# A change to a kernel

A Trainium2 kernel in raw Bass. Each change is traced through the code before it is run; then its result is given, and at the end why.

## The inputs

From the reference program:

~~~python
D_MODEL = 1024
BATCH = 1
SEQ = 128
DEPTH = 1
DEC_BATCH = 1
DEC_SEQ = 128
PAST_LEN = 128
GRID_W = 64
POOL_WIDTH = 512
POOL_GROUPS = 4
POOL_GROUP_DIM = POOL_WIDTH // POOL_GROUPS
POOL_WINDOWS = (2, 4, 8, 16)
RWKV_WIDTH = 512
RWKV_HEAD_SIZE = 64
RWKV_HEADS = RWKV_WIDTH // RWKV_HEAD_SIZE
DECAY_LORA = 64
AAA_LORA = 64
GATE_LORA = 128
N_EXPERTS = 32
TOP_K = 4
D_FF = 1024
SWIGLU_ALPHA = 1.702
SWIGLU_LIMIT = 7.0
RMS_EPS = 1e-6
GN_EPS = 1e-5 * RWKV_HEAD_SIZE
N_MOD = 6
OFF_R = POOL_WIDTH
OFF_MERGE = OFF_R + 3 * RWKV_WIDTH + 2 * DECAY_LORA + 2 * AAA_LORA + GATE_LORA
IN_COLS = OFF_MERGE + 2 * D_MODEL
SHIFT_COLS = OFF_MERGE - OFF_R
kernel_name = "pool_birwkv7_moe_prefix_dit"
~~~

The reference program's inputs, by name, type and shape:

~~~text
x_prompt: float32 [1, 128, 1024]
x_sample: float32 [1, 128, 1024]
state_fwd: float32 [1, 1, 8, 64, 64]
state_bwd: float32 [1, 1, 8, 64, 64]
c: float32 [1, 1024]
c_ctx: float32 [1024]
w_mod: float32 [1, 1024, 6144]
b_mod: float32 [1, 6144]
norm_mix_w: float32 [1, 1024]
w_in: float32 [1, 1024, 4480]
b_merge: float32 [1, 2048]
pool_w: float32 [1, 4, 128, 128]
pool_scale: float32 [1, 512]
w_pool_out: float32 [1, 512, 1024]
shift_mu: float32 [1, 1920]
decay_w0: float32 [1, 2, 512]
decay_w2: float32 [1, 2, 64, 512]
iclr_a0: float32 [1, 2, 512]
iclr_a2: float32 [1, 2, 64, 512]
gate_w2: float32 [1, 128, 512]
k_k: float32 [1, 512]
k_a: float32 [1, 512]
r_k: float32 [1, 8, 64]
ln_x_w: float32 [1, 512]
ln_x_b: float32 [1, 512]
w_rwkv_out: float32 [1, 512, 1024]
w_o: float32 [1, 1024, 1024]
norm_ffn_w: float32 [1, 1024]
router_w: float32 [1, 1024, 32]
router_b: float32 [1, 32]
expert_w_gu: float32 [1, 32, 1024, 2048]
expert_b_gu: float32 [1, 32, 2048]
expert_w_down: float32 [1, 32, 1024, 1024]
expert_b_down: float32 [1, 32, 1024]
norm_final_w: float32 [1024]
~~~

## The kernel

This version passes the check below. Parts that the changes do not touch are left out, as marked.

~~~python
import concourse.bass as bass
from concourse import mybir
from contextlib import ExitStack
F32 = mybir.dt.float32
I32 = mybir.dt.int32
U32 = mybir.dt.uint32
ALU = mybir.AluOpType
ACT = mybir.ActivationFunctionType
AX = mybir.AxisListType
P = 128
D = 1024
T = 128
NS = 2
TT = NS * T
KT = D // P
# ... lines 16 to 24 left out
NE = 32
FF = 1024
SLOTS = 64
# ... lines 28 to 34 left out
RING = 12
FRING = 8
CW = 2048
GU_UNITS = 4
DN_UNITS = 2
NU = GU_UNITS + DN_UNITS
ONCE = {9: (2, 3), 22: (4, 5)}
FIRST, SECOND = ONCE
# ... lines 43 to 45 left out
MW = D // MG
ORDER = [12, 13, 14, 4, 5, 6, 7, 0, 1, 2, 3, 8, 9, 10, 11]
POS = {t: n for n, t in enumerate(ORDER)}
def front_chunks():
    out, at = [], {}
    def add(kind, i, slot):
        if kind == "A":
            out.append(("w_mod", D * (i // MC), D, 2 * (i % MC), slot, ("moda_mm", i + 1)))
        elif kind == "B":
            out.append(("w_mod", D * (2 + i // MC), D, 2 * (i % MC), slot, ("modb_mm", i + 1)))
# ... lines 56 to 90 left out
NF = len(CHUNKS)
# ... lines 92 to 98 left out
FRONT_USES = [sum(slot_of(c) == s for c in range(NF)) for s in range(RING)]
def trunk_kernel(nc, A, O, scratch):
    ctx = ExitStack()
    sems = {}
    def S(name):
        if name not in sems:
            sems[name] = ctx.enter_context(nc.semaphore(name))
        return sems[name]
    def sb(name, shape, dt=F32):
        return ctx.enter_context(nc.sbuf_tensor(name, shape, dt))
    ring = sb("ring", [P, RING, CW])
# ... lines 110 to 136 left out
    epsr = sb("epsr", [P, 1])
# ... lines 138 to 143 left out
    x = sb("x", [P, NS, D])
    stat = sb("stat", [P, 8])
    hnT = sb("hnT", [P, KT, TT])
# ... lines 147 to 186 left out
    mt6 = hnT[:].rearrange("p k t -> p (k t)").rearrange("p (s d i t) -> p s d i t", s=NS, d=2, i=2 * NT)
    s0p = hnT[:, 0:4, :].rearrange("p k t -> p (k t)").rearrange("p (i h v) -> p i h v", i=2 * NT, h=2)
# ... lines 189 to 212 left out
    gt2 = [spare[:], poolw[:].rearrange("p g t -> p (g t)")]
# ... lines 214 to 223 left out
    actT = pmT[:].rearrange("p c t -> p (c t)")[:, 512:1024].rearrange("p (j h s) -> p j h s", j=4, h=2)
    ysb = [kk[:].rearrange("p c t -> p (c t)")[:, 0:512], raw[:].rearrange("p c t -> p (c t)")[:, 512:1024]]
    combT = kk[:, 3, :].rearrange("p (s t) -> p s t", s=NS)
    pwt = kk[:].rearrange("p c t -> p (c t)")[:, 512:768].rearrange("p (i t) -> p i t", i=NS)
    p2 = vt[:, 0, 0:256].rearrange("p (i s) -> p i s", i=NS)
    pw = vt[:, 0, 256:512].rearrange("p (i s) -> p i s", i=NS)
    sele = vt[:, 1, 0:SLOTS]
    lg = sb("lg", [P, NS, NE])
    top8 = sb("top8", [P, NS, 8])
    idx8 = sb("idx8", [P, NS, 8], U32)
    idxf = sb("idxf", [P, NS, 8])
    tw = sb("tw", [P, NS, 4])
    twn = sb("twn", [P, NS, 4])
    sel = sb("sel", [P, NS, NE])
    comb = sb("comb", [P, NS, NE])
    tick = sb("tick", [P, 1])
    rank = sb("rank", [P, NS, NE])
    cst = vt[:, 1, SLOTS:SLOTS + NS * NE].rearrange("p (s e) -> p s e", s=NS)
    gf = gate[:].rearrange("p c t -> p (c t)")
    oh4 = gf[:, 512:768].rearrange("p (s j e) -> p s j e", s=NS, j=4)
    cw4 = gf[:, 768:1024].rearrange("p (s j e) -> p s j e", s=NS, j=4)
    cnt = sb("cnt", [NE, 8])
    fl = sb("fl", [NE, 3])
    posc = sb("posc", [NE, 3])
    oh16 = sb("oh16", [NE, 3, EXTRA])
    e16 = sb("e16", [NE, 2, EXTRA])
    item = sb("item", [1, ITEMS + 1], I32)
    base = sb("base", [P, ITEMS])
    fstat = sb("fstat", [P, 4])
    more = sb("more", [P, 2, CW])
    msf, x1f, prf, xf = (a[:].rearrange(r) for a, r in ((kt_, "p d s c t -> p (d s c t)"), (hnT, "p k t -> p (k t)"),
                                                        (pr, "p c t -> p (c t)"), (x, "p s c -> p (s c)")))
    once = {2: ((area[:, 1024:2048], area[:, 2048:3072]), (x1f[:, 0:1024], x1f[:, 1024:2048])),
# ... lines 257 to 263 stand in the diff
        return ring[:, slot_of(c), 0:rt * n].rearrange("p (k n) -> p k n", k=rt)
    def arrived(eng, c):
        eng.wait_ge(S(f"slot{slot_of(c)}_full"), 16 * USE[c])
    rwv = {n: A[n] for n in ("w_in", "w_mod", "w_pool_out", "w_rwkv_out", "w_o")}
    def unit_bank(u):
        return banks[2 + u % 2][:, 0:TT]
    MODA_BANK = (5, 7)
    CUM_BANK = (4, 5, 6, 7, 4, 5, 4, 5)
    U_BANK = ((4, 5), (6, 7), (4, 5), (6, 7))
    UNITS = [u for r in range(4) for u in (("R", r), ("X", r))] + [("M", m) for m in range(16)]
    AFTER = {n: i + 1 for names in (
        ("prmT", "xnT", "prbT", "pcnt", "gate0", "gate1", "s0", "norm", "inorm", "vt0", "vt1", "rk", "pooled", "mixed"),
        ("grow", "mean", "var", "istd", "shift", "shiftb", "logits", "rank", "sums", "pos", "list")) for i, n in enumerate(names)}
    DONE = {n: i + 1 for i, n in enumerate(("shift", "rws", "sqsum", "r2", "sel", "top", "extra", "e16", "comb", "combT", "items"))}
    IDENT, MASKS, LISTS = 1, 2, 3
    block = ctx.enter_context(nc.Block())
    @block.sync
    def _(sp):
        sp.dma_start(x[:, 0, :], A["x_prompt"][0]).then_inc(S("x_in"), 16)
        sp.dma_start(x[:, 1, :], A["x_sample"][0]).then_inc(S("x_in"), 16)
        def rows(dst, at, ap, n, s):
            sp.dma_start(dst[at:at + n, :], ap).then_inc(S(s), 16)
        def r128(ap):
            return ap.rearrange("(n p) -> n p", p=P)
        rows(rows_a, 0, r128(A["c_ctx"]), 8, "rows_a_in")
        rows(rows_a, 8, r128(A["c"][0]), 8, "rows_a_in")
        rows(rows_a, 16, r128(A["b_mod"][0]), 48, "rows_a_in")
        rows(rows_a, 64, r128(A["norm_mix_w"][0]), 8, "rows_a_in")
        rows(rows_a, 72, r128(A["norm_ffn_w"][0]), 8, "rows_a_in")
        rows(rows_a, 80, r128(A["b_merge"][0]), 16, "rows_a_in")
# ... lines 294 to 334 left out
        def unit_src(e, u):
            if u < GU_UNITS:
                return A["expert_w_gu"][0][bass.ds(e, 1), 2 * P * u:2 * P * (u + 1), :].rearrange("o (p i) n -> p (o i n)", i=2)
            r = 4 * P * (u - GU_UNITS)
# ... lines 339 to 344 left out
        def once_half(u, i):
            src = unit_src(FIRST if u in ONCE[FIRST] else SECOND, u)
# ... lines 347 to 387 left out
        sp.wait_ge(S("late_mm"), AFTER["sums"])
        once_half(3, 1)
        def expert(it, e):
            for u in range(NU):
                sp.wait_ge(S("chunk_used"), it * NU + (u + 1 - NU))
                expert_unit(e, u)
        def after(e, units, of):
            for u in units:
                sp.wait_ge(S("chunk_used"), NU * e + u + 1)
                expert_unit(of, u)
        def around(e):
            others = [u for u in range(NU) if u not in ONCE[e]]
            after(e - 1, others, e)
            after(e - 1, ONCE[e], e + 1)
            after(e, others, e + 1)
        with sp.Fori(1, FIRST) as it:
            expert(it, it)
        around(FIRST)
        with sp.Fori(FIRST + 2, SECOND) as it:
            expert(it, it)
        around(SECOND)
        with sp.Fori(SECOND + 2, NE - 1) as it:
            expert(it, it)
        sp.wait_ge(S("late_dve"), DONE["items"])
        n_items = sp.value_load(item[0:1, ITEMS:ITEMS + 1], min_val=NE, max_val=NE + EXTRA)
        with sp.Fori(NE - 1, n_items) as it:
            expert(it, sp.value_load(item[0:1, bass.ds(it, 1)], min_val=0, max_val=NE - 1))
# ... lines 415 to 419 left out
    def _(pool):
# ... lines 421 to 443 left out
        step(g.memset(epsr[:], RMS_EPS))
# ... lines 445 to 454 left out
        for h in range(2):
            r = slice(h * HS, (h + 1) * HS)
# ... lines 457 to 467 left out
        step(g.iota(iotai[:], [[0, 2], [1, SLOTS]], base=0, channel_multiplier=0))
# ... lines 469 to 474 left out
        signal(g.tensor_scalar(thr3[:], iota2[:, 0:3], float(SLOTS), float(SLOTS), ALU.mult, ALU.add), "consts_ready", LISTS)
# ... lines 476 to 495 left out
        for h in range(2):
            r = slice(h * HS, (h + 1) * HS)
            signal(g.tensor_copy(s0p[r, :, h, :], s0t[r, :, :]), "s0p_ready", h + 1)
        pool.wait_ge(S("y_mm"), 2)
        for s in range(NS):
            pool.dma_start(gbc[:, s, :], scratch[0, s:s + 1, :].to_broadcast([P, D])).then_inc(S("gbc_in"), 16)
        for s in range(NS):
            pool.dma_start(scale2[:, s, :], scratch[2, s:s + 1, :].to_broadcast([P, D])).then_inc(S("mod_in"), 16)
        for s in range(NS):
            pool.dma_start(shift2[s], scratch[3, s:s + 1, :].to_broadcast([P, D])).then_inc(S("mod_in"), 16)
        for h in range(2):
            pool.dma_start(gt2[1][h * SLOTS:(h + 1) * SLOTS, :],
                           scratch[1, 1:2, h * 512:(h + 1) * 512].to_broadcast([SLOTS, 512])).then_inc(S("gt2_in"), 16)
# ... lines 509 to 511 left out
        for h in range(2):
            pool.dma_start(gt2[0][h * SLOTS:(h + 1) * SLOTS, :],
                           scratch[1, 0:1, h * 512:(h + 1) * 512].to_broadcast([SLOTS, 512])).then_inc(S("gt2_in"), 16)
# ... lines 515 to 519 left out
    def _(pe):
        mm = nc.tensor.matmul
# ... lines 522 to 569 left out
        def merge_tile(m):
# ... lines 571 to 573 left out
            for k in range(KT):
                last = mm(o, ring_in(c)[:, k, (m % 2) * P:(m % 2 + 1) * P], hnT[:, k, :], start=(k == 0), stop=(k == KT - 1))
# ... lines 576 to 581 left out
        def proj(n):
# ... lines 583 to 591 left out
            for i in range(KT):
# ... lines 593 to 595 left out
                last = mm(banks[n % 2][:, 0:TT], w[:, k, o:o + P], hnT[:, k, :], start=(i == 0), stop=(i == KT - 1))
            last.then_inc(S("proj_done"), 1)
        def decay_mm():
# ... lines 599 to 601 left out
            for s in range(NS):
                for d in range(2):
                    r = slice(d * HS, (d + 1) * HS)
                    last = mm(banks[4 + 2 * d + s][:, :], pr[r, 12, s * T:(s + 1) * T], w2[d][r, :], start=True, stop=True)
                last.then_inc(S("z_done"), 1)
        def iclr_mm():
            pe.wait_ge(S("mix_done"), POS[13] + 1)
            for j in range(2):
                pe.wait_ge(S("zb_ready"), j + 3)
                for q in (2 * j, 2 * j + 1):
                    for d in range(2):
                        r = slice(d * HS, (d + 1) * HS)
# ... lines 614 to 648 left out
        def inorm_mm():
# ... lines 650 to 652 left out
            for q in range(NT):
                r = slice(32 * q, 32 * q + 32)
                last = mm(banks[4 + q][:, 0:TT], spread[r, :], hst[r, :], start=True, stop=True)
            last.then_inc(S("front_mm"), 1)
        def u_mats(s, d):
# ... lines 658 to 661 left out
            for q in range(NT):
                for h in range(2):
                    r = slice(h * HS, (h + 1) * HS)
# ... lines 665 to 682 left out
        def pool_proj(c):
# ... lines 684 to 686 left out
            for s in range(NS):
                for k in range(KT):
                    last = mm(banks[s][:, 256 * c:256 * c + 256], hnT[:, k, s * T:(s + 1) * T], w[:, k, :],
# ... lines 690 to 784 left out
        def m5(n):
# ... lines 786 to 789 left out
            for q in range(NT):
                for a in range(2):
                    r = slice(a * HS, (a + 1) * HS)
                    last = mm(banks[n % 2][r, q * HS:(q + 1) * HS], Um[r, 4 * n + q, r], Ym[r, 4 * n + q, r], start=True, stop=True)
            last.then_inc(S("m5_mm"), 1)
        def x5(n):
# ... lines 796 to 803 left out
            for q in range(NT):
                for a in range(2):
                    r, c = slice(a * HS, (a + 1) * HS), slice(a * HS + 32, (a + 1) * HS)
# ... lines 807 to 810 left out
        LO, HI = slice(0, HS), slice(HS, P)
# ... lines 812 to 840 left out
        def kq(s, d):
# ... lines 842 to 846 left out
            for q in range(NT):
                for h in range(2):
                    r = slice(h * HS, (h + 1) * HS)
                    last = mm(banks[2 + h][:, q * T:(q + 1) * T], bt[r, d, s, q, :], qr[r, d, s, q, 1, :], start=True, stop=True)
            last.then_inc(S("kq_mm"), 1)
        def kq_state(s, d):
            n = 2 * s + d
            for p in range(2):
# ... lines 855 to 862 left out
                for q in (2 * p, 2 * p + 1):
                    for h in range(2):
                        r = slice(h * HS, (h + 1) * HS)
# ... lines 866 to 868 left out
        def z(s, d):
# ... lines 870 to 879 left out
            for q in range(NT):
# ... lines 881 to 883 left out
                for h in range(2):
                    o = slice((2 * q + h) * HS, (2 * q + h + 1) * HS)
# ... lines 886 to 897 left out
        def y(s):
            pe.wait_ge(S("u_ev"), 2 * s + 2)
            pe.wait_ge(S("kq_ev"), 12 * s + 12)
            for q in range(NT):
                for d in range(2):
# ... lines 903 to 908 left out
                    if s == 1:
                        for h in range(2):
                            r = slice(h * HS, (h + 1) * HS)
# ... lines 912 to 982 left out
        for q in range(NT):
            r = slice(32 * q, 32 * q + 32)
# ... lines 985 to 1001 left out
        def logits(c):
            pe.wait_ge(S("x1a_ready"), c + 1)
            pe.wait_ge(S("x1d_ready"), c + 1)
            for k in (2 * c, 2 * c + 1):
                for s in range(NS):
                    last = mm(banks[4 + s][:, 0:NE], hnT[:, k, s * T:(s + 1) * T], rws[:, s, k, :], start=(k == 0), stop=(k == KT - 1))
# ... lines 1008 to 1034 left out
        mm(banks[6][:, NE:2 * NE], ones[:], sel[:, 0, :], start=False, stop=True, skip_group_check=True)
# ... lines 1036 to 1038 left out
        def gather(first=False):
            for s in range(NS):
# ... lines 1041 to 1044 left out
                for h in range(2):
                    last = mm(banks[6][h * SLOTS:(h + 1) * SLOTS, :], p2[:, s, 0:SLOTS], x2t[:, s, h * 512:(h + 1) * 512],
# ... lines 1047 to 1054 left out
        G, L, DN = banks[4], banks[5], banks[7]
        def up_bias(b, r):
            for h in range(2):
                q = slice((r + h) * NE, (r + h + 1) * NE)
                last = mm(b[h * SLOTS:(h + 1) * SLOTS, :], sele[q, :], bgu[q, :], start=True, stop=False)
            return last
        pe.wait_ge(S("bgu_in"), 64)
        pe.wait_ge(S("sele_ready"), 1)
        up_bias(L, 2)
        up_bias(G, 0).then_inc(S("sele_used"), 1)
# ... lines 1065 to 1068 left out
        mm(banks[7][0:NE, 65:66], upp[0:NE, 0:NE], cnt[:, 1:2], start=True, stop=True).then_inc(S("late_mm"), 1)
        pe.wait_ge(S("xgt_ready"), 1)
        gather_turn()
        def list_mm():
            pe.wait_ge(S("late_dve"), DONE["e16"])
            mm(banks[7][:, 66:67], ones[0:NE, :], cnt[:, 1:2], start=True, stop=True)
            mm(banks[7][:, 96:96 + EXTRA], eidx[0:NE, :], e16[:, 0, :], start=True, stop=True)
            mm(banks[7][:, 128:128 + EXTRA], ones[0:NE, :], e16[:, 1, :], start=True, stop=True)
            pe.wait_ge(S("late_dve"), DONE["comb"])
            for s in range(NS):
                for h in range(2):
                    last = mm(banks[7][h * SLOTS:h * SLOTS + NE, 256 + s * T:256 + (s + 1) * T], comb[:, s, :], ident[:], start=True, stop=True)
            last.then_inc(S("late_mm"), 1)
        def down_bias():
            pe.wait_ge(S("late_dve"), DONE["combT"])
            for s in range(NS):
                for h in range(2):
                    r = slice(h * SLOTS, h * SLOTS + NE)
                    mm(banks[2 * s + h][:, :], combT[r, s, :], bdg[r, s, :], start=False, stop=True, skip_group_check=True)
        def from_ring(u, i, j):
            return ring[:, 2 * u + i, 1024 * j:1024 * (j + 1)]
        def from_once(u, i, j):
            return once[u][i][j]
        def up_part(u, b, j, w):
            for i in range(2):
                for h in range(2):
                    last = mm(b[h * SLOTS:(h + 1) * SLOTS, :], xg[:, 2 * (u % 2) + i, u // 2, :], w(u, i, j)[:, h * 512:(h + 1) * 512],
                              start=False, stop=(u == GU_UNITS - 1 and i == 1))
            return last
        def unit_in(it, u, skipped):
# ... lines 1099 to 1105 stand in the diff
                    once_in(u)
                else:
# ... lines 1108 to 1117 stand in the diff
            pe.wait_ge(S("act_ready"), it + 1)
            for i in range(4):
                last = tr(G[:, i * P:(i + 1) * P], act_[:, i::4], ident[:])
            last.then_inc(S("actT_done"), 1)
            pe.wait_ge(S("pw_ready"), it + 1)
            for s in range(NS):
                last = tr(L[:, s * T:(s + 1) * T], pw[:, s, :], ident[:])
            last.then_inc(S("pwt_done"), 1)
            pe.wait_ge(S("xgt_ready"), it + 2)
            gather_turn()
            pe.wait_ge(S("actT_ready"), it + 1)
            for u in range(DN_UNITS):
                if GU_UNITS + u in outside:
                    once_in(GU_UNITS + u)
# ... lines 1132 to 1153 stand in the diff
        with pe.Fori(FIRST + 1, MIDDLE) as it:
            expert(it, ONCE[FIRST])
        list_mm()
        down_bias()
        with pe.Fori(MIDDLE, SECOND) as it:
            expert(it, ONCE[FIRST])
        expert(SECOND, ONCE[FIRST], ONCE[SECOND])
        with pe.Fori(SECOND + 1, NE - 1) as it:
            expert(it, ONCE[FIRST] + ONCE[SECOND])
# ... lines 1163 to 1169 stand in the diff
        act.wait_ge(S("x_in"), 32)
        act.wait_ge(S("consts_ready"), IDENT)
        for s in range(NS):
            af(junk[:, s, :], x[:, s, :], ACT.Square, accum_out=stat[:, s:s + 1]).then_inc(S("sq_done"), 1)
        act.wait_ge(S("sq_done"), 2)
        af(stat[:, 2:4], stat[:, 0:2], ACT.Sqrt, bias=epsr[:], scale=1.0 / D).then_inc(S("rms1_ready"), 1)
        act.wait_ge(S("prm_ready"), 1)
        af(csig[:].rearrange("p s k -> p (s k)"), prm[:, 0:16], ACT.Sigmoid).then_inc(S("csig_ready"), 1)
        for g in range(2):
            act.wait_ge(S("moda_mm"), MC * (g + 1))
            af(mrow_a[:, g, :], banks[MODA_BANK[g]][:, 0:TT], ACT.Copy).then_inc(S("mrow_ready"), 1)
        act.wait_ge(S("front_mm"), AFTER["xnT"])
        act.wait_ge(S("moda_ready"), 1)
        for k in range(4):
            for s in range(NS):
                o = (k % 2) * TT + s * T
                last = af(hnT[:, k, s * T:(s + 1) * T], banks[1 + k // 2][:, o:o + T], ACT.Identity,
                          bias=moda[:, 0, k, s:s + 1], scale=moda[:, 1, k, s:s + 1])
            last.then_inc(S("hna_ready"), 1)
        def raw_out(n):
            act.wait_ge(S("proj_done"), n + 1)
            if n >= 4:
                act.wait_ge(S("mix_done"), n - 3)
            af(raw[:, n % 4, :], banks[n % 2][:, 0:TT], ACT.Copy).then_inc(S("raw_copied"), 1)
        def b_out(r):
            act.wait_ge(S("modb_mm"), MC * (r + 1))
            af(mrow_b[:, r, :], unit_bank(2 * r), ACT.Copy).then_inc(S("fill_used"), 1)
        def b_turn_out(r):
            act.wait_ge(S("modbt_mm"), r + 1)
            af(modt[:, r, :, :].rearrange("p (j h) s -> p h j s", h=2),
               unit_bank(2 * r + 1).rearrange("p (h j s) -> p h j s", h=2, j=MG)[:, :, :, 0:NS], ACT.Copy).then_inc(S("fill_used"), 1)
        def merge_out(m):
# ... lines 1202 to 1204 left out
            af(merge[:, m, :], unit_bank(m), ACT.Sigmoid, bias=prm[:, 80 + m:81 + m]).then_inc(S("fill_used"), 1)
# ... lines 1206 to 1208 left out
        def iclr_out(j):
            d = j // 2
            act.wait_ge(S("a_done"), min(j + 1, 2))
            for q in range(2 * (j % 2), 2 * (j % 2) + 2):
                last = af(aa[:, d, q, :], banks[4 + j][:, (q % 2) * TT:(q % 2 + 1) * TT], ACT.Sigmoid,
                          bias=prb[:, 19 + 4 * d + q:20 + 4 * d + q])
# ... lines 1215 to 1218 left out
        def cum_out(i):
# ... lines 1220 to 1224 left out
            af(qr[:, d, s, 2 * t2:2 * t2 + 2, 0, :], excl, ACT.Exp, scale=-DECAY)
            af(qr[:, d, s, 2 * t2:2 * t2 + 2, 1, :], incl, ACT.Exp, scale=-DECAY)
            if s == 1:
                af(pms[:, d * NT + 2 * t2:d * NT + 2 * t2 + 2], ps[:, :, d * T], ACT.Exp, scale=DECAY)
            af(bt[:, d, s, 2 * t2:2 * t2 + 2, :], incl, ACT.Exp, scale=DECAY).then_inc(S("cum_used"), 1)
# ... lines 1230 to 1261 left out
        af(hst, banks[6][:, 0:TT], ACT.Sqrt).then_inc(S("nrm_ready"), 1)
# ... lines 1263 to 1294 left out
        for j in range(2):
            for g in (2 * j, 2 * j + 1):
                last = af(pmT[:, g, :], banks[4 + j][:, (g % 2) * TT:(g % 2 + 1) * TT], ACT.Copy, scale=prb[:, 15 + g:16 + g])
# ... lines 1298 to 1306 left out
        def yt5_out(n):
            act.wait_ge(S("x5_mm"), n + 1)
            for a in range(2):
                r, c = slice(a * HS, a * HS + 32), slice(a * HS + 32, (a + 1) * HS)
                last = af(YTm[r, 4 * n:4 * n + 4, c], banks[4 + n % 2][r, 0:TT].rearrange("p (q t) -> p q t", q=NT)[:, :, 32:HS], ACT.Copy, scale=-1.0)
# ... lines 1312 to 1318 left out
        LO, HI = slice(0, HS), slice(HS, P)
# ... lines 1320 to 1322 left out
        def x6_out(s, d):
            act.wait_ge(S("x6_mm"), 2 * s + d + 1)
            ms_ = slice(16 * s + 8 * d, 16 * s + 8 * d + 8)
# ... lines 1326 to 1329 left out
            af(dst, ps.rearrange("p (i t) -> p i t", i=2 * NT), ACT.Copy, scale=-1.0).then_inc(S("x6_ev"), 1)
        def z_out(s, d):
# ... lines 1332 to 1336 left out
            af(zs[:, d, :, :].rearrange("p i v -> p (i v)"), banks[d][:, :], ACT.Copy, scale=-1.0).then_inc(S("z_ev"), 1)
# ... lines 1338 to 1361 left out
        for h in range(2):
            r = slice(h * HS, (h + 1) * HS)
# ... lines 1364 to 1375 left out
        af(hst, banks[5][:, 0:TT], ACT.Sqrt, bias=epsg[:], scale=1.0 / HS).then_inc(S("gstd_ready"), 1)
        def x1_out(c):
            act.wait_ge(S("x1t_mm"), c + 1)
            af(hnT[:, 2 * c, :], banks[XT[2 * (c % 2)]][:, 0:TT], ACT.Copy).then_inc(S("x1a_ready"), 1)
        for n in range(8):
            c, s = n // 2, n % 2
            act.wait_ge(S("wo_used"), n + 1)
            af(sqj[n], x[:, s, 256 * c:256 * (c + 1)], ACT.Square, accum_out=sqp[:, s, c:c + 1]).then_inc(S("sq_done"), 1)
            if c and s == 0:
                x1_out(c - 1)
        x1_out(3)
        act.wait_ge(S("late_dve"), DONE["sqsum"])
        af(stat[:, 6:8], stat[:, 4:6], ACT.Sqrt, bias=epsr[:], scale=1.0 / D).then_inc(S("rms2_ready"), 1)
        act.wait_ge(S("late_dve"), DONE["top"])
        for s in range(NS):
            last = af(tw[:, s, :], top8[:, s, 0:4], ACT.Exp, bias=fstat[:, s:s + 1])
        last.then_inc(S("exp_ready"), 1)
        def gathered_out(n):
            act.wait_ge(S("gathered"), n)
            af(xgt, banks[6][:, :], ACT.Copy).then_inc(S("xgt_ready"), 1)
        def gather_turn_out(n):
            act.wait_ge(S("xgT_done"), n)
            af(xg.rearrange("p k h s -> p (k h s)"), banks[6][:, :], ACT.Copy).then_inc(S("xg_ready"), 1)
        gathered_out(1)
        gather_turn_out(1)
        def expert(it):
            act.wait_ge(S("g_ready"), it + 1)
            af(sgb, gsb, ACT.Sigmoid, scale=ALPHA).then_inc(S("sg_ready"), 1)
            gathered_out(it + 2)
            act.wait_ge(S("pwt_done"), it + 1)
            af(pwt.rearrange("p s t -> p (s t)"), banks[5][:, 0:TT], ACT.Copy).then_inc(S("pwt_ready"), 1)
            gather_turn_out(it + 2)
        with act.Fori(0, NE - 1) as it:
            expert(it)
        act.wait_ge(S("late_dve"), DONE["items"])
        n_items = act.value_load(item[0:1, ITEMS:ITEMS + 1], min_val=NE, max_val=NE + EXTRA)
        with act.Fori(NE - 1, n_items) as it:
            expert(it)
# ... lines 1414 to 1424 stand in the diff
    @block.vector
    def _(dve):
        v = nc.vector
        MUL, ADD, SUB = ALU.mult, ALU.add, ALU.subtract
        n = [0]
        def step(ins):
            n[0] += 1
            ins.then_inc(S("dve_step"), 1)
        def sync():
            dve.wait_ge(S("dve_step"), n[0])
        def own(ins):
            step(ins)
            sync()
        def last_of(name, count):
            dve.wait_ge(S(name), count)
        def bc(ap, m):
            return ap.unsqueeze(1).to_broadcast([P, m, ap.shape[-1]])
        def col(ap, m):
            return ap.unsqueeze(2).to_broadcast([P, ap.shape[-1], m])
        dve.wait_ge(S("front_mm"), AFTER["prmT"])
        v.tensor_copy(prm[:], banks[0][:, 0:96]).then_inc(S("prm_ready"), 1)
        dve.wait_ge(S("rms1_ready"), 1)
        own(v.reciprocal(stat[:, 0:2], stat[:, 2:4]))
        for s in range(NS):
            v.tensor_scalar(xn[:, s, :], x[:, s, :], stat[:, s:s + 1], None, MUL).then_inc(S("xn_ready"), 1)
        last_of("prm_ready", 1)
        dve.wait_ge(S("csig_ready"), 1)
        v.tensor_tensor(cpad[:, :, 0:NS].rearrange("p k s -> p s k"), prm[:, 0:16].rearrange("p (s k) -> p s k", s=NS), csig[:], MUL).then_inc(S("cpad_ready"), 1)
        own(v.reduce_sum(par4[:], ident[:].rearrange("p (n j) -> p j n", j=4), axis=AX.X))
        own(v.tensor_tensor(par2[:], par4[:, 0:2], par4[:, 2:4], ADD))
# ... lines 1455 to 1458 left out
        step(v.tensor_scalar(mu[:, 0, :], m15, -1.0, 1.0, MUL, ADD))
# ... lines 1460 to 1463 left out
        v.tensor_scalar(kam[:], prb[:, 31:35], -1.0, 1.0, MUL, ADD).then_inc(S("prb_ready"), 1)
        dve.wait_ge(S("modat_mm"), 2)
        for g in range(2):
            step(v.tensor_tensor(moda[:, g, :, :].rearrange("p (j h) s -> p h j s", h=2),
                                 banks[6][:, g * MW:(g + 1) * MW].rearrange("p (h j s) -> p h j s", h=2, j=MG)[:, :, :, 0:NS],
                                 prm[:, 16 + KT * g:16 + KT * (g + 1)].rearrange("p (j h) -> p h j", h=2).unsqueeze(3).to_broadcast([P, 2, MG, NS]), ADD))
        sync()
        v.scalar_tensor_tensor(moda[:, 1, :, :], moda[:, 1, :, :], 1.0, col(prm[:, 64:72], NS), ADD, MUL).then_inc(S("moda_ready"), 1)
        last_of("moda_ready", 1)
        dve.wait_ge(S("front_mm"), AFTER["xnT"])
        for k in range(4, KT):
            for s in range(NS):
                o = (k % 2) * TT + s * T
                last = v.tensor_scalar(hnT[:, k, s * T:(s + 1) * T], banks[1 + k // 2][:, o:o + T], moda[:, 1, k, s:s + 1],
                                       moda[:, 0, k, s:s + 1], MUL, ADD)
# ... lines 1479 to 1482 left out
        step(v.tensor_scalar(tri[:, 1, T:T + 1], rowlo[:], -1.0, None, ADD))
        v.tensor_scalar(tri[:, 1, 0:T], mqr[:, 1, 1, :], rowlo[:], -1.0, ADD, ADD).then_inc(S("tri_ready"), 1)
# ... lines 1485 to 1492 left out
        def mix(n):
# ... lines 1494 to 1498 left out
            def add(dst, src, j):
                return v.scalar_tensor_tensor(dst, src, mu[:, j, ct:ct + 1], dst, MUL, ADD)
# ... lines 1501 to 1507 left out
        def scan_ops(s):
            ts = slice(s * T, (s + 1) * T)
# ... lines 1510 to 1522 left out
        for i in range(4):
            dve.wait_ge(S("z_done"), i % 2 + 1)
            v.tensor_tensor(sig[:, i // 2, i % 2, :], banks[4 + i][:, :], w0row[:, i // 2, :], ADD).then_inc(S("zb_ready"), 1)
# ... lines 1526 to 1534 left out
        for d in range(2):
            for q in range(NT):
                step(v.tensor_scalar(kd[:, d, q, :], aa[:, d, q, :], prb[:, 31 + q:32 + q], kam[:, q:q + 1], MUL, ADD))
# ... lines 1538 to 1574 left out
        own(v.tensor_tensor(raw[:], kd[:, 0, :, :], kd[:, 1, :, :], ADD))
# ... lines 1576 to 1580 left out
        for b in range(4):
            r = slice(32 * b, 32 * b + 32)
# ... lines 1583 to 1602 left out
        for b in range(4):
            r = slice(32 * b, 32 * b + 32)
# ... lines 1605 to 1609 left out
        for b in range(4):
            r = slice(32 * b, 32 * b + 32)
# ... lines 1612 to 1616 left out
        own(v.tensor_tensor(modb[:].rearrange("p g k s -> p (g k) s"), modt[:].rearrange("p g k s -> p (g k) s"),
                            col(prm[:, 32:64], NS), ADD))
        step(v.scalar_tensor_tensor(modb[:, 2, :, :], modb[:, 2, :, :], 1.0, col(prm[:, 72:80], NS), ADD, MUL))
# ... lines 1620 to 1626 left out
        def y5_out(n):
            dve.wait_ge(S("x5_mm"), n + 1)
            for a in range(2):
                r, c = slice(a * HS + 32, (a + 1) * HS), slice(a * HS, a * HS + 32)
# ... lines 1631 to 1648 left out
        def y_out(s):
            dve.wait_ge(S("y_mm"), s + 1)
            v.tensor_tensor(kk[:, :, s * T:(s + 1) * T], banks[0][:].rearrange("p (q t) -> p q t", q=NT),
                            corr[:, :, s * T:(s + 1) * T], ADD).then_inc(S("y_evac"), 1)
# ... lines 1653 to 1689 left out
        for q in range(NT):
            step(v.tensor_scalar(kk[:, q, :], kk[:, q, :], prb[:, 39 + q:40 + q], prb[:, 43 + q:44 + q], MUL, ADD))
# ... lines 1692 to 1696 left out
        own(v.tensor_scalar(cnt[:, 4:4 + NS], banks[7][0:NE, 0:NS], rtb[:, 0:1], None, ADD))
# ... lines 1698 to 1709 left out
        for m in range(KT):
            dve.wait_ge(S("rout_mm"), m + 1)
            own(v.tensor_tensor(gate[:, m % 4, :], merge[:, KT + m, :], banks[m % 4][:, 0:TT], MUL))
            v.tensor_tensor(ms[:, m, :], ms[:, m, :], gate[:, m % 4, :], ADD).then_inc(S("rout_used"), 1)
        dve.wait_ge(S("late_mm"), AFTER["shiftb"])
        step(v.tensor_copy(cst, banks[7][:, NE:NE + NS * NE].rearrange("p (s e) -> p s e", s=NS)))
        def x1_out(c):
            dve.wait_ge(S("x1t_mm"), c + 1)
            v.tensor_copy(hnT[:, 2 * c + 1, :], banks[XT[2 * (c % 2) + 1]][:, 0:TT]).then_inc(S("x1d_ready"), 1)
        def expert_row(e):
            v.tensor_copy(sele, quad[:, bass.ds(e, 1)].to_broadcast([P, SLOTS])).then_inc(S("sele_ready"), 1)
        expert_row(0)
        dve.wait_ge(S("gbc_in"), 32)
        for c in range(4):
            for s in range(NS):
                i = 2 * c + s
                dve.wait_ge(S("wo_mm"), i + 1)
                cs = slice(256 * c, 256 * c + 256)
                own(v.tensor_tensor(corr[:, i % 4, :], banks[i % 2][:, 0:256], gbc[:, s, cs], MUL))
                v.tensor_tensor(x[:, s, cs], x[:, s, cs], corr[:, i % 4, :], ADD).then_inc(S("wo_used"), 1)
# ... lines 1730 to 1733 left out
            if c < 3:
                last_of("wo_used", 2 * c + 2)
                for s in range(NS):
                    step(v.tensor_tensor(x2t[:, s, cs], x[:, s, cs], scale2[:, s, cs], MUL))
        x1_out(3)
        dve.wait_ge(S("sq_done"), 10)
        v.reduce_sum(stat[:, 4:6], sqp, axis=AX.X).then_inc(S("late_dve"), 1)
        last_of("wo_used", 8)
        for s in range(NS):
            step(v.tensor_tensor(x2t[:, s, cs], x[:, s, cs], scale2[:, s, cs], MUL))
        dve.wait_ge(S("rms2_ready"), 1)
        sync()
        v.reciprocal(stat[:, 4:6], stat[:, 6:8]).then_inc(S("late_dve"), 1)
        last_of("late_dve", DONE["r2"])
        def choose(n, e):
            for s in range(NS):
                last = v.tensor_scalar(p2[:, s, :], iota2[:], base[:, bass.ds(n, 1)], rank[:, s, bass.ds(e, 1)], ADD, ALU.is_equal)
            last.then_inc(S("sel_ready"), 1)
        dve.wait_ge(S("late_mm"), AFTER["logits"])
        for s in range(NS):
            step(v.scalar_tensor_tensor(lg[:, s, :], banks[4 + s][:, 0:NE], stat[:, 4 + s:5 + s], cst[:, s, :], MUL, ADD))
# ... lines 1755 to 1763 left out
        def over_choices(ap):
            return ap.unsqueeze(3).to_broadcast([P, NS, 4, NE])
        iot = iota2[:, 0:NE].unsqueeze(1).unsqueeze(1).to_broadcast([P, NS, 4, NE])
        own(v.tensor_tensor(oh4, iot, over_choices(idxf[:, :, 0:4]), ALU.is_equal))
        v.reduce_sum(sel[:], oh4.rearrange("p s j e -> p s e j"), axis=AX.X).then_inc(S("late_dve"), 1)
        last_of("late_dve", DONE["sel"])
        v.scalar_tensor_tensor(x2t[:, 0, :], x2t[:, 0, :], stat[:, 4:5], shift2[0], MUL, ADD).then_inc(S("x2_ready"), 1)
        dve.wait_ge(S("late_mm"), AFTER["rank"])
        own(v.scalar_tensor_tensor(rank[:], banks[6][:, 0:2 * NE].rearrange("p (s e) -> p s e", s=NS), 1.0, sel[:], ADD, MUL))
        choose(0, 0)
        v.scalar_tensor_tensor(x2t[:, 1, :], x2t[:, 1, :], stat[:, 5:6], shift2[1], MUL, ADD).then_inc(S("x2_ready"), 1)
        v.tensor_scalar(fstat[:, 0:2], top8[:, :, 0], -1.0, None, MUL).then_inc(S("late_dve"), 1)
        own(v.tensor_copy(cnt[:, 0:1], banks[7][0:NE, 64:65]))
        own(v.tensor_scalar(fl[:], thr3[0:NE, :], cnt[:, 0:1], None, ALU.is_lt))
        v.reduce_sum(cnt[:, 1:2], fl[:], axis=AX.X).then_inc(S("late_dve"), 1)
        dve.wait_ge(S("late_mm"), AFTER["pos"])
        own(v.tensor_copy(cnt[:, 2:3], banks[7][0:NE, 65:66]))
        own(v.tensor_scalar(posc[:], iota3[0:NE, :], cnt[:, 2:3], None, ADD))
        for c in range(3):
            own(v.tensor_scalar(oh16[:, c, :], iota2[0:NE, 0:EXTRA], posc[:, c:c + 1], fl[:, c:c + 1], ALU.is_equal, MUL))
        step(v.tensor_tensor(e16[:, 0, :], oh16[:, 0, :], oh16[:, 1, :], ADD))
        own(v.scalar_tensor_tensor(e16[:, 1, :], oh16[:, 1, :], 2.0, oh16[:, 0, :], MUL, ADD))
        step(v.tensor_tensor(e16[:, 0, :], e16[:, 0, :], oh16[:, 2, :], ADD))
        own(v.scalar_tensor_tensor(e16[:, 1, :], oh16[:, 2, :], 3.0, e16[:, 1, :], MUL, ADD))
        v.tensor_scalar(e16[:, 1, :], e16[:, 1, :], float(SLOTS), None, MUL).then_inc(S("late_dve"), 1)
        dve.wait_ge(S("exp_ready"), 1)
        own(v.reduce_sum(fstat[:, 2:4], tw[:], axis=AX.X))
        own(v.reciprocal(fstat[:, 2:4], fstat[:, 2:4]))
        own(v.tensor_tensor(twn[:], tw[:], fstat[:, 2:4].unsqueeze(2).to_broadcast([P, NS, 4]), MUL))
        own(v.tensor_tensor(cw4, oh4, over_choices(twn[:]), MUL))
# ... lines 1794 to 1800 stand in the diff
            last.then_inc(S("pw_ready"), 1)
            dve.wait_ge(S("pw_ready"), it + 1)
            dve.wait_ge(S("gathered"), it + 1)
            choose(it + 1, nxt)
            dve.wait_ge(S("g_mm"), it + 1)
            v.tensor_scalar(gsb, banks[4][:, :], LIMIT, None, ALU.min).then_inc(S("g_ready"), 1)
            dve.wait_ge(S("g_ready"), it + 1)
            dve.wait_ge(S("sg_ready"), it + 1)
            v.tensor_tensor(sgb, gsb, sgb, MUL).then_inc(S("gl_done"), 1)
            dve.wait_ge(S("chunk_used"), it * NU + GU_UNITS)
            v.tensor_scalar(lcb, banks[5][:, :], LIMIT, -LIMIT, ALU.min, ALU.max).then_inc(S("lin_done"), 1)
            dve.wait_ge(S("lin_done"), it + 1)
            dve.wait_ge(S("gl_done"), it + 1)
            v.scalar_tensor_tensor(act_, lcb, 1.0, sgb, ADD, MUL).then_inc(S("act_ready"), 1)
            dve.wait_ge(S("actT_done"), it + 1)
# ... lines 1816 to 1824 stand in the diff
        last_of("x2_ready", 1)
        for s in range(NS):
            step(v.tensor_tensor(bdg[:, s, :], bdn, gt2[s], MUL))
        dve.wait_ge(S("late_mm"), AFTER["list"])
        for h in range(2):
            r = slice(h * SLOTS, h * SLOTS + NE)
            step(v.tensor_copy(combT[r, :, :].rearrange("p s t -> p (s t)"), banks[7][r, 256:512]))
        sync()
        v.tensor_copy(tick[:], ones[:, 0:1]).then_inc(S("late_dve"), 1)
        step(v.tensor_copy(item[0:1, NE:NE + EXTRA], banks[7][0:1, 96:96 + EXTRA]))
        step(v.tensor_scalar(base[:, NE:NE + EXTRA], banks[7][:, 128:128 + EXTRA], 1.0, None, ADD))
        own(v.tensor_scalar(item[0:1, ITEMS:ITEMS + 1], banks[7][0:1, 66:67], float(NE), None, ADD))
        v.tensor_copy(tick[:], ones[:, 0:1]).then_inc(S("late_dve"), 1)
        with dve.Fori(MIDDLE, NE - 1) as it:
            expert(it, it, it + 1)
        dve.wait_ge(S("late_dve"), DONE["items"])
        n_items = dve.value_load(item[0:1, ITEMS:ITEMS + 1], min_val=NE, max_val=NE + EXTRA)
# ... lines 1842 to 1852 stand in the diff
                cs = slice(512 * h, 512 * h + 512)
                v.scalar_tensor_tensor(x[:, s, cs], banks[2 * s + h][:, :], fstat[:, 2 + s:3 + s], wfin[h], MUL, MUL).then_inc(S("out_ready"), 1)
    return ctx
_INS = ['x_prompt', 'x_sample', 'state_fwd', 'state_bwd', 'c', 'c_ctx', 'w_mod', 'b_mod', 'norm_mix_w', 'w_in', 'b_merge',
        'pool_w', 'pool_scale', 'w_pool_out', 'shift_mu', 'decay_w0', 'decay_w2', 'iclr_a0', 'iclr_a2', 'gate_w2',
        'k_k', 'k_a', 'r_k', 'ln_x_w', 'ln_x_b', 'w_rwkv_out', 'w_o', 'norm_ffn_w', 'router_w', 'router_b',
        'expert_w_gu', 'expert_b_gu', 'expert_w_down', 'expert_b_down', 'norm_final_w']
_OUTS = [(1, 128, 1024), (1, 128, 1024), (1, 1, 8, 64, 64), (1, 1, 8, 64, 64)]
def kernel(**inputs):
    import numpy as np
    import concourse.bacc as bacc
    from concourse.bass_utils import run_bass_kernel_spmd
    nc = bacc.Bacc("TRN2", target_bir_lowering=False, num_devices=1, dynamic_dma_scratch_size=2048)
    arrays, A = {}, {}
    for name in _INS:
        a = np.ascontiguousarray(inputs[name])
        arrays[f"in_{name}"] = a
        A[name] = nc.dram_tensor(f"in_{name}", a.shape, mybir.dt.from_np(a.dtype), kind="ExternalInput").ap()
    outs = [nc.dram_tensor(f"out_{i}", s, F32, kind="ExternalOutput").ap() for i, s in enumerate(_OUTS)]
    scratch = nc.dram_tensor("gate_rows", (4, NS, D), F32, kind="Internal").ap()
    ctx = trunk_kernel(nc, A, outs, scratch)
    ctx.close()
    r = run_bass_kernel_spmd(nc, [arrays], core_ids=[0])
    return tuple(r.results[0][f"out_{i}"] for i in range(4))
~~~

## The check

Each version is built for the chip and then run in the instruction-level simulator with its race detector on. The run must end, and the outputs must be finite and agree with the reference within bounds. A version can fail by a data race, a semaphore race, a deadlock, NaN or inf, wrong values, a read of memory that it has not written, or a refusal by the build. The simulator fills memory that was never written with NaN and refuses most reads of bytes that still belong to an earlier tile. The race detector takes semaphore waits and drains, with what follows from them, as order. Queue order serves between TensorE's matmuls and transposes, except in the row-tile case below; on another engine it does not order a compute instruction's write after an earlier compute instruction's read, whatever the distance. It also counts as data races, when nothing orders them, two engines on one PSUM bank and 32-partition quadrant, reads included; two matmuls from different row tiles of one tiling mode into one bank and quadrant; and two Pool instructions in which different Q7 cores both read or both write the same 16 partitions, the cores being counted from each operand's start partition. A wait on an engine's compute instruction covers its earlier compute instructions. Most reads of SBUF or PSUM bytes last written under another tensor's name are refused, padding included.

## Change 1, to the kernel above

~~~diff
--- before.py
+++ after.py
@@ -257,7 +257,8 @@
             3: ((area[:, 3072:4096], prf[:, 2048:3072]), (xf[:, 0:1024], xf[:, 1024:2048])),
             4: ((msf[:, 0:1024], msf[:, 1024:2048]), (prf[:, 0:1024], prf[:, 1024:2048])),
             5: ((more[:, 0, 0:1024], more[:, 0, 1024:2048]), (more[:, 1, 0:1024], more[:, 1, 1024:2048]))}
-    banks = [ctx.enter_context(nc.psum_tensor(f"bank{i}", [P, 512], F32)) for i in range(8)]
+    sums = ctx.enter_context(nc.psum_tensor("sums", [P, 4, 512], F32))
+    banks = [sums[:, i, :] for i in range(4)] + [ctx.enter_context(nc.psum_tensor(f"bank{i}", [P, 512], F32)) for i in range(4, 8)]
     def ring_in(c):
         n = CHUNKS[c][2]
         rt = min(KT, CW // n)
@@ -1099,7 +1100,8 @@
             pe.wait_ge(S(f"slot{2 * u}_full"), it * 16 + 16 * (FRONT_USES[2 * u] + 1 - (u in skipped)))
         def once_in(u):
             pe.wait_ge(S(f"slot{2 * u + 1}_full"), 16 * (FRONT_USES[2 * u + 1] + (3 if u == 3 else 2)))
-        def expert(it, skipped, outside=()):
+        def expert(it, skipped, outside=(), end=False):
+            at_once = GU_UNITS - 1 if end else 2
             pe.wait_ge(S("xg_ready"), it + 1)
             for u in range(GU_UNITS):
                 if u in outside:
@@ -1108,10 +1110,10 @@
                     unit_in(it, u, skipped)
                 w = from_once if u in outside else from_ring
                 last = up_part(u, G, 0, w)
-                if u < 2:
+                if u < at_once:
                     up_part(u, L, 1, w).then_inc(S("chunk_used"), 1)
             last.then_inc(S("g_mm"), 1)
-            for u in range(2, GU_UNITS):
+            for u in range(at_once, GU_UNITS):
                 up_part(u, L, 1, from_once if u in outside else from_ring).then_inc(S("chunk_used"), 1)
             pe.wait_ge(S("sel_ready"), it + 2)
             gather()
@@ -1132,22 +1134,40 @@
                 else:
                     unit_in(it, GU_UNITS + u, skipped)
                 w = from_once if GU_UNITS + u in outside else from_ring
-                for i in range(4):
+                for c in range(2 if end and u else 1):
+                    cs = slice(256 * c, 256 * c + 256) if end and u else slice(0, 512)
+                    for i in range(4):
+                        for h in range(2):
+                            last = mm(DN[h * SLOTS:(h + 1) * SLOTS, cs], actT[:, i, u, :],
+                                      w(GU_UNITS + u, i // 2, i % 2)[:, h * 512 + cs.start:h * 512 + cs.stop],
+                                      start=(u == 0 and i == 0), stop=(u == DN_UNITS - 1 and i == 3))
+                    if end and u and c == 0:
+                        last.then_inc(S("dn_half"), 1)
+                last.then_inc(S("chunk_used"), 1)
+            def next_bias():
+                pe.wait_ge(S("sele_ready"), it + 2)
+                up_bias(L, 2)
+                up_bias(G, 0).then_inc(S("sele_used"), 1)
+            pe.wait_ge(S("pwt_ready"), it + 1)
+            if end:
+                for c in range(2):
+                    cs = slice(256 * c, 256 * c + 256)
+                    for s in range(NS):
+                        pe.wait_ge(S("ysb_ready"), it * 4 - 2 * (NE - 1) + (2 * c + s + 1))
+                        for h in range(2):
+                            r = slice(h * SLOTS, (h + 1) * SLOTS)
+                            last = mm(banks[2 * s + h][:, cs], pwt[r, s, :], ysb[s][r, cs], start=False, stop=True, skip_group_check=True)
+                        if c:
+                            last.then_inc(S(("scattered_ctx", "scattered_lat")[s]), 1)
+                next_bias()
+            else:
+                next_bias()
+                for s in range(NS):
+                    pe.wait_ge(S("ysb_ready"), it * NS + (s + 1))
                     for h in range(2):
-                        last = mm(DN[h * SLOTS:(h + 1) * SLOTS, :], actT[:, i, u, :], w(GU_UNITS + u, i // 2, i % 2)[:, h * 512:(h + 1) * 512],
-                                  start=(u == 0 and i == 0), stop=(u == DN_UNITS - 1 and i == 3))
-                last.then_inc(S("chunk_used"), 1)
-            pe.wait_ge(S("pwt_ready"), it + 1)
-            pe.wait_ge(S("sele_ready"), it + 2)
-            up_bias(L, 2)
-            up_bias(G, 0).then_inc(S("sele_used"), 1)
-            for s in range(NS):
-                pe.wait_ge(S("ysb_ready"), it * NS + (s + 1))
-                for h in range(2):
-                    r = slice(h * SLOTS, (h + 1) * SLOTS)
-                    last = mm(banks[2 * s + h][:, :], pwt[r, s, :], ysb[s][r, :], start=False, stop=True, skip_group_check=True)
-                last.then_inc(S(("scattered_ctx", "scattered_lat")[s]), 1)
-        pe.wait_ge(S("slot1_full"), 16 * (FRONT_USES[1] + 1))
+                        r = slice(h * SLOTS, (h + 1) * SLOTS)
+                        last = mm(banks[2 * s + h][:, :], pwt[r, s, :], ysb[s][r, :], start=False, stop=True, skip_group_check=True)
+                    last.then_inc(S(("scattered_ctx", "scattered_lat")[s]), 1)
         with pe.Fori(0, FIRST) as it:
             expert(it, ())
         expert(FIRST, (), ONCE[FIRST])
@@ -1163,7 +1183,7 @@
         pe.wait_ge(S("late_dve"), DONE["items"])
         n_items = pe.value_load(item[0:1, ITEMS:ITEMS + 1], min_val=NE, max_val=NE + EXTRA)
         with pe.Fori(NE - 1, n_items) as it:
-            expert(it, ONCE[FIRST] + ONCE[SECOND])
+            expert(it, ONCE[FIRST] + ONCE[SECOND], end=True)
     @block.scalar
     def _(act):
         af = nc.scalar.activation
@@ -1414,11 +1434,10 @@
         af(fstat[:, 2:4], stat[:, 6:8], ACT.Sqrt, bias=epsr[:], scale=1.0 / D).then_inc(S("sq_done"), 1)
         for s in range(NS):
             act.wait_ge(S(("scattered_ctx", "scattered_lat")[s]), n_items)
-            for h in range(2):
-                af(hnT[:, 2 * (2 * s + h):2 * (2 * s + h) + 2, :].rearrange("p k t -> p (k t)"), banks[2 * s + h][:, :], ACT.Square,
-                   accum_out=stat[:, 2 * s + h:2 * s + h + 1]).then_inc(S("sq_done"), 1)
-            act.wait_ge(S("sum_ready"), s + 1)
-            af(fstat[:, 2 + s:3 + s], fstat[:, s:s + 1], ACT.Sqrt, bias=epsr[:], scale=1.0 / D).then_inc(S("rms3_ready"), 1)
+            af(hnT[:, 4 * s:4 * s + 4, :].rearrange("p k t -> p (k t)"), sums[:, 2 * s:2 * s + 2, :].rearrange("p b n -> p (b n)"), ACT.Square,
+               accum_out=stat[:, s:s + 1]).then_inc(S("sq_done"), 1)
+            act.wait_ge(S("sq_done"), 12 + s)
+            af(fstat[:, 2 + s:3 + s], stat[:, s:s + 1], ACT.Sqrt, bias=epsr[:], scale=1.0 / D).then_inc(S("rms3_ready"), 1)
         for h in range(2):
             act.wait_ge(S("out_ready"), 3 + h)
             act.dma_start(O[1][0][:, h * 512:(h + 1) * 512], x[:, 1, h * 512:(h + 1) * 512]).then_inc(S("stored"), 16)
@@ -1794,7 +1813,7 @@
         v.reduce_sum(comb[:], cw4.rearrange("p s j e -> p s e j"), axis=AX.X).then_inc(S("late_dve"), 1)
         dve.wait_ge(S("gt2_in"), 64)
         last_of("late_dve", DONE["comb"])
-        def expert(it, e, nxt):
+        def expert(it, e, nxt, end=False):
             dve.wait_ge(S("sel_ready"), it + 1)
             for s in range(NS):
                 last = v.tensor_scalar(pw[:, s, :], p2[:, s, :], comb[:, s, bass.ds(e, 1)], None, MUL)
@@ -1816,9 +1835,19 @@
             v.tensor_copy(actT.rearrange("p j h s -> p (j h s)"), banks[4][:, :]).then_inc(S("actT_ready"), 1)
             dve.wait_ge(S("sele_used"), it + 1)
             expert_row(nxt)
-            dve.wait_ge(S("chunk_used"), it * NU + NU)
-            v.tensor_tensor(ysb[0], banks[7][:, :], gt2[0], MUL).then_inc(S("ysb_ready"), 1)
-            v.tensor_tensor(ysb[1], banks[7][:, :], gt2[1], MUL).then_inc(S("ysb_ready"), 1)
+            if end:
+                for c in range(2):
+                    cs = slice(256 * c, 256 * c + 256)
+                    if c:
+                        dve.wait_ge(S("chunk_used"), it * NU + NU)
+                    else:
+                        dve.wait_ge(S("dn_half"), it - (NE - 2))
+                    for s in range(NS):
+                        v.tensor_tensor(ysb[s][:, cs], banks[7][:, cs], gt2[s][:, cs], MUL).then_inc(S("ysb_ready"), 1)
+            else:
+                dve.wait_ge(S("chunk_used"), it * NU + NU)
+                v.tensor_tensor(ysb[0], banks[7][:, :], gt2[0], MUL).then_inc(S("ysb_ready"), 1)
+                v.tensor_tensor(ysb[1], banks[7][:, :], gt2[1], MUL).then_inc(S("ysb_ready"), 1)
         with dve.Fori(0, MIDDLE) as it:
             expert(it, it, it + 1)
         dve.wait_ge(S("bdn_in"), 64)
@@ -1842,11 +1871,9 @@
         with dve.Fori(NE - 1, n_items) as it:
             e = dve.value_load(item[0:1, bass.ds(it, 1)], min_val=0, max_val=NE - 1)
             nxt = dve.value_load(item[0:1, bass.ds(it + 1, 1)], min_val=0, max_val=NE - 1)
-            expert(it, e, nxt)
+            expert(it, e, nxt, end=True)
         dve.wait_ge(S("wfin_in"), 32)
         for s in range(NS):
-            dve.wait_ge(S("sq_done"), 13 + 2 * s)
-            v.tensor_tensor(fstat[:, s:s + 1], stat[:, 2 * s:2 * s + 1], stat[:, 2 * s + 1:2 * s + 2], ADD).then_inc(S("sum_ready"), 1)
             dve.wait_ge(S("rms3_ready"), s + 1)
             own(v.reciprocal(fstat[:, 2 + s:3 + s], fstat[:, 2 + s:3 + s]))
             for h in range(2):
~~~

### Trace

1. The hunks, in order.
 - `banks[0..3]` become views `sums[:, i, :]` of one PSUM tensor `sums` [P,4,512]; `bank4..7` stay separate.
 - PE `expert` gains `end` and `at_once` (3 for the end trips, else 2), which splits the L (bank 5) matmuls around `g_mm`.
 - The down projection into DN (bank 7) splits unit 1 into columns 0:256 and 256:512 when `end`, with a new semaphore `dn_half`. The scatter into banks 0-3 splits the same way, and `next_bias` moves behind it. The line `pe.wait_ge(S("slot1_full"), 16 * (FRONT_USES[1] + 1))` goes.
 - The last PE loop passes `end=True`.
 - ACT: one Square per s over two banks, into `hnT[:, 4s:4s+4]` and `stat[:, s]`. The wait becomes `sq_done` 12+s, and Sqrt reads `stat[:, s]`.
 - DVE `expert` gains `end`, with four half-width writes of `ysb`. The final `sum_ready` add and its `sq_done` wait go.

2. PSUM space. `sums` takes 4 × 512 × 4 = 8192 bytes, banks 0-3; four more tensors of 2048 bytes fill banks 4-7. That totals 16384 bytes, exactly 16 KiB. Each view starts on a bank boundary, so a matmul of 512 columns stays in one bank. All writers and readers of these banks now go under the name `sums`. No unwritten or renamed bytes arise.

3. ACT Square reads `sums[:, 2*s:2*s+2, :]`, whose two bank rows are contiguous: 1024 fp32. The Trainium skill's errata page says trn2 can read multiple PSUM banks with one instruction. The output `hnT[:, 4*s:4*s+4, :]` is 4 × 256 = 1024 elements, which matches. For s=0 these are k rows 0-3, the same bytes as the two old halves. The operand is legal.

4. `sq_done` counts. The old DVE waits were 13 and 15 after two Squares each, so the value before the loop is 11. Now Square s=0 makes 12 and the wait is 12; Square s=1 makes 13 and the wait is 13. The Sqrt into `fstat[:, 2+s]` follows the earlier Sqrt into `fstat[:, 2:4]` (increment 11), covered by the same wait. DVE reads `fstat[:, 2+s]` after `rms3_ready` s+1. The removed DVE wait ordered only the removed add, and `rms3_ready` now carries that order. Nothing is lost here.

5. Does ACT or DVE meet PE in banks 0-3 at the end? For s=0, ACT waits `scattered_ctx` >= n_items, which in an end trip is incremented at c=1 on the last matmul of s=0. PE then still writes banks 2 and 3 while ACT reads 0 and 1: different banks. DVE reads banks 0 and 1 for the output after `rms3_ready` 1, while ACT reads 2 and 3. Separate again.

6. `ysb_ready` counts, NE=32. Trips 0-30 give 62. At it=31 PE waits 124 - 62 + 1 = 63, then 64 (c=0), 65, 66 (c=1). DVE increments in the order c=0 s=0, s=1, then c=1 s=0, s=1. At it=32 the first wait is 128 - 62 + 1 = 67, after 66. These match. `dn_half`: at it=31 DVE waits 31 - 30 = 1, and PE has incremented once; at it=32 it waits 2. Matching too.

7. Is there a cycle from moving `next_bias`? PE in trip `it` waits `ysb_ready` before raising `sele_used` to it+2. DVE for `ysb` needs `sele_used` it+1 (raised in the trip before), `dn_half` and `chunk_used` it*6+6. All are raised before PE's scatter, so there is no deadlock. L is still guarded by `pwt_ready` and G by `actT_ready`.

8. `at_once` = 3: units 0, 1 and 2 write L before `g_mm`, unit 3 after. DVE reads bank 5 only after `chunk_used` it*6+4, and G only after `g_mm`. Each of the four units still increments `chunk_used` once. This part is ordered.

9. Now the split in bank 7. In an end trip with u=1, c=0, the last matmul does `last.then_inc(S("dn_half"), 1)`. PE goes straight on to c=1, eight matmuls into `DN[h*64:(h+1)*64, 256:512]`, with no wait between. DVE passes `dve.wait_ge(S("dn_half"), it - (NE - 2))` and runs `v.tensor_tensor(ysb[s][:, cs], banks[7][:, cs], ...)` on columns 0:256, reading partitions 0-127. So at it=31 PE may be writing bank 7, quadrants 0-3, while DVE reads bank 7, quadrants 0-3. Do disjoint columns help? The Trainium skill's PSUM page says a collision is by bank × quadrant, disjoint columns included, and the check counts it as a race. Does any wait order them? The c=1 matmuls wait for nothing from DVE; `chunk_used` +6 orders only DVE's c=1 reads behind them, not DVE's c=0 reads before or after. The first two `tensor_tensor` instructions are unordered with the c=1 matmuls. This occurs on every run, as the loop 31..n_items has at least one trip (n_items >= NE).

10. The removed `slot1_full` wait. `unit_in` waits only on `slot{2u}_full`, for u=0 slot 0. The passing code waited for one increment of `slot1_full` beyond `FRONT_USES[1]`, so some DMA on that semaphore exists; no `once` unit uses slot 1. The issuing lines (347-387) are left out. If it loads `ring[:, 1]` for expert 0, then `from_ring(0, 1, j)` likely reads it unordered, since no printed wait takes that DMA's count. An earlier hidden wait cannot be excluded, so this stays a likely second race, also of the same kind, and met earlier in time.

11. Ranking. The counts, shapes and operands close. The bank 7 overlap between PE's second column half and DVE's read of the first rests wholly on printed lines and holds on every schedule. The slot 1 read is probable and comes at expert 0. Both are data races, so the forecast is that the race detector reports a data race, by a PSUM bank conflict if not already by slot 1.

Verdict before the run: it fails with a data race (chance of passing: 4 in 100).

### Result

The version failed with a data race.

~~~text
RaceCondition: Single-core race (core 0)
READ(ring) without proper synchronization with prior op WRITE(ring) that updates slot1_full to 128, but this READ only waited on slot1_full >= 112. The prior op is SDMA packets on HWDGE queue of SP (qSPDynamicHW) engines 0,1,2,3,4,5,6,7,8,9,10,11,12,13,14,15 (#93 on engine 0).
Prior Instruction I-190 :  SP DMACopy wait:S[wo_mm]>=8 out=[dt.float32@ring_set+2048:[[24576, 128], [1, 2048]]] in=[dt.float32@in_expert_w_gu_set+2048:[[4096, 128], [1, 2048]]] queue=qSPDynamicHW mode=Copy oob_is_err=True cce_op=AluOpType.bypass single_packet=False ant_dge_precooked=True  update:S[slot1_full]+=16
Current Instruction I-2333 :  PE Matmult out=[dt.float32@bank4_set:[[512, 64], [1, 512]]] in=[dt.float32@ring_set+2048:[[24576, 128], [1, 512]], dt.float32@gate_set+128:[[1024, 128], [1, 64]]] start_tensor_calc=False stop_tensor_calc=False tile_size=(128, 64) tile_position=(0, 0) 
~~~

## Trying a fix

Step 10 found it: the removed wait, FRONT_USES[1] + 1 = 8 uses, was the 128 of I-190; PE's I-2333 waited only for 112. Restoring it cures this read. Step 9's bank 7 race also needs mending: column half 1 moves to G, free between `actT_ready` and `next_bias`.

~~~diff
--- before.py
+++ after.py
@@ -1135,9 +1135,9 @@
                     unit_in(it, GU_UNITS + u, skipped)
                 w = from_once if GU_UNITS + u in outside else from_ring
-                for c in range(2 if end and u else 1):
-                    cs = slice(256 * c, 256 * c + 256) if end and u else slice(0, 512)
+                for c in range(2 if end else 1):
+                    cs = slice(256 * c, 256 * c + 256) if end else slice(0, 512)
                     for i in range(4):
                         for h in range(2):
-                            last = mm(DN[h * SLOTS:(h + 1) * SLOTS, cs], actT[:, i, u, :],
+                            last = mm((DN, G)[c][h * SLOTS:(h + 1) * SLOTS, cs], actT[:, i, u, :],
                                       w(GU_UNITS + u, i // 2, i % 2)[:, h * 512 + cs.start:h * 512 + cs.stop],
                                       start=(u == 0 and i == 0), stop=(u == DN_UNITS - 1 and i == 3))
@@ -1169,4 +1169,5 @@
                         last = mm(banks[2 * s + h][:, :], pwt[r, s, :], ysb[s][r, :], start=False, stop=True, skip_group_check=True)
                     last.then_inc(S(("scattered_ctx", "scattered_lat")[s]), 1)
+        pe.wait_ge(S("slot1_full"), 16 * (FRONT_USES[1] + 1))
         with pe.Fori(0, FIRST) as it:
             expert(it, ())
@@ -1844,5 +1845,5 @@
                         dve.wait_ge(S("dn_half"), it - (NE - 2))
                     for s in range(NS):
-                        v.tensor_tensor(ysb[s][:, cs], banks[7][:, cs], gt2[s][:, cs], MUL).then_inc(S("ysb_ready"), 1)
+                        v.tensor_tensor(ysb[s][:, cs], banks[(7, 4)[c]][:, cs], gt2[s][:, cs], MUL).then_inc(S("ysb_ready"), 1)
             else:
                 dve.wait_ge(S("chunk_used"), it * NU + NU)
~~~

The restored wait orders slot 1's load before expert 0. In end trips DVE reads bank 7 while PE writes bank 4. PE enters bank 4 after `actT_ready`, and `next_bias` overwrites it only after the last `ysb_ready` wait. Each half starts and stops its own group, and no semaphore count changes. The main risk is a fault hidden behind the first, such as the two-bank Square or an order in left-out lines. Chance of passing: 88 in 100.

The patched version passed the check.

The run confirms that the patched version passes in the simulator; it was not run on a chip. The restored wait cures the reported read and gives up only the removal of that one line. The `G` hunk keeps the early read of the first half, at the price of splitting unit 0 as well in end trips. No run tested that hunk alone, so the bank 7 race it answers is argued from the code.

## Why change 1 failed

A read of a DMA's destination must be ordered after that DMA's data has landed, which the full count of that DMA shows, by a wait on its own engine or through one that this engine's waits follow from. The message gives this rule for the ring, and the Trainium skill's DMA page agrees that once the full increment has arrived, the data has landed; here the completion of the slot 0 DMA, issued before this one, does not vouch for this one. Before the change, the one wait ahead of the expert loops protected the first read of slot 1, because `unit_in` waits on `slot{2 * u}_full`. A chip could multiply stale front weights for expert 0, so the hazard is real there; how often it would strike is not run.

The trace in hindsight. The forecast was right. The reported cause stands in step 10, but step 9 decided the forecast and step 11 ranked the slot 1 read only "probable". Step 10 rested on the left-out issuing lines; the message settles its doubt: the copy exists, and no earlier wait covers it.

Step 9's bank 7 overlap follows from printed lines, but no run reported it: the message names only the ring, and the patched version mends both places at once.

To carry over. When a one-time wait before a loop is removed, list every slot the first trip reads and match each to an order that shows its own DMA's data landed, such as after its full count, by a direct wait or through other waits. When an accumulator is split by columns for early reading, check that the half being written and the half being read do not share a PSUM bank and quadrant, unless a wait orders the write and the read.
